# A change to a kernel

A Trainium2 kernel in raw Bass. Each change is traced through the code before it is run; then its result is given, and at the end why.

## The inputs

From the reference program:

~~~python
D_MODEL = 2048
BATCH = 1
SEQ = 512
DEPTH = 1
DEC_BATCH = 8
DEC_SEQ = 1
PAST_LEN = 4096
PAGE_SIZE = 128
MIX_WIDTH = D_MODEL
POOL_WIDTH = D_MODEL // 4
POOL_WINDOWS = (2, 4, 8, 16)
POOL_GROUPS = len(POOL_WINDOWS)
POOL_GROUP_DIM = POOL_WIDTH // POOL_GROUPS
POOL_STATE = max(POOL_WINDOWS) - 1
CONV_WIDTH = D_MODEL // 4
CONV_K = 3
ATT_WIDTH = MIX_WIDTH - POOL_WIDTH - CONV_WIDTH
HEAD_DIM = 128
N_HEADS = ATT_WIDTH // HEAD_DIM
D_FF = ((8 * D_MODEL // 3 + 255) // 256) * 256
FFN_K = 3
QBLOCK = 128
EPS = 1e-6
D_IN = POOL_WIDTH + 3 * CONV_WIDTH + 3 * ATT_WIDTH + N_HEADS
kernel_name = "hybrid_pool_conv_fox_step"
_drawn_inputs = setup_inputs
def setup_inputs(seed: int = 0) -> dict:
    key = jax.random.key(seed)
    ks = jax.random.split(key, 32)
    f32 = jnp.float32
    n_pages = PAST_LEN // PAGE_SIZE
    n_used = DEC_BATCH * n_pages
    n_pool = n_used + max(1, n_used // 4)
    nrm = lambda k, shape: jax.random.normal(k, shape, f32)
    perm = jax.random.permutation(ks[0], n_pool)[:n_used]
    page_table = perm.reshape(DEC_BATCH, n_pages).astype(jnp.int32)
    return {
        "x_prompt": nrm(ks[1], (BATCH, SEQ, D_MODEL)),
        "x_sample": nrm(ks[2], (DEC_BATCH, DEC_SEQ, D_MODEL)),
        "cache_k": nrm(ks[3], (DEPTH, n_pool, PAGE_SIZE, N_HEADS, HEAD_DIM)),
        "cache_v": nrm(ks[4], (DEPTH, n_pool, PAGE_SIZE, N_HEADS, HEAD_DIM)),
        "cache_logf": jax.nn.log_sigmoid(2.5 + nrm(ks[5], (DEPTH, n_pool, PAGE_SIZE, N_HEADS))),
        "state_pool": nrm(ks[6], (DEPTH, DEC_BATCH, POOL_STATE, POOL_WIDTH)),
        "state_conv": nrm(ks[7], (DEPTH, DEC_BATCH, CONV_K - 1, CONV_WIDTH)),
        "state_ffn": nrm(ks[8], (DEPTH, DEC_BATCH, FFN_K - 1, D_FF)),
        "page_table": page_table,
        "norm1_g": 1.0 + 0.05 * nrm(ks[9], (DEPTH, D_MODEL)),
        "w_in": nrm(ks[10], (DEPTH, D_MODEL, D_IN)) * D_MODEL ** -0.5,
        "b_f": jax.random.uniform(ks[11], (DEPTH, N_HEADS), f32, 1.0, 4.0),
        "pool_w": nrm(ks[12], (DEPTH, POOL_GROUPS, POOL_GROUP_DIM, POOL_GROUP_DIM)) * POOL_GROUP_DIM ** -0.5,
        "pool_scale": 1.0 + 0.05 * nrm(ks[13], (DEPTH, POOL_WIDTH)),
        "conv_w": nrm(ks[14], (DEPTH, CONV_K, CONV_WIDTH)) * CONV_K ** -0.5,
        "q_norm_g": 1.0 + 0.05 * nrm(ks[15], (DEPTH, HEAD_DIM)),
        "k_norm_g": 1.0 + 0.05 * nrm(ks[16], (DEPTH, HEAD_DIM)),
        "out_norm_g": 1.0 + 0.05 * nrm(ks[17], (DEPTH, MIX_WIDTH)),
        "w_o": nrm(ks[18], (DEPTH, MIX_WIDTH, D_MODEL)) * MIX_WIDTH ** -0.5,
        "norm2_g": 1.0 + 0.05 * nrm(ks[19], (DEPTH, D_MODEL)),
        "w_up": nrm(ks[20], (DEPTH, D_MODEL, 2 * D_FF)) * D_MODEL ** -0.5,
        "ffn_conv_w": nrm(ks[21], (DEPTH, FFN_K, D_FF)) * FFN_K ** -0.5,
        "ffn_conv_b": 0.02 * nrm(ks[22], (DEPTH, D_FF)),
        "w_down": nrm(ks[23], (DEPTH, D_FF, D_MODEL)) * D_FF ** -0.5,
    }
def setup_inputs(seed=0):
    import zlib
    import numpy as np
    out = dict(_drawn_inputs(seed))
    spreads = {}
    factors = {'pool_scale': 2.98, 'ffn_conv_b': 7.335}
    for name, (base, spread) in spreads.items():
        noise = np.random.default_rng([zlib.crc32(name.encode()), seed]).standard_normal(out[name].shape)
        drawn = base * np.exp(spread * noise) if base else spread * noise
        out[name] = __import__('jax').numpy.asarray(drawn.astype(out[name].dtype))
    for name, factor in factors.items():
        out[name] = (out[name] * factor).astype(out[name].dtype)
    return out
~~~

## The kernel

This version passes the check below. Parts that the changes do not touch are left out, as marked.

~~~python
import concourse.bass as bass
import numpy as np
from concourse import mybir
from contextlib import ExitStack
F32 = mybir.dt.float32
F32R = mybir.dt.float32r
I32 = mybir.dt.int32
ALU = mybir.AluOpType
ACT = mybir.ActivationFunctionType
AX = mybir.AxisListType
P = 128
D_MODEL = 2048
SEQ = 512
DEC = 8
T = SEQ + DEC
# ... lines 16 to 18 left out
PAST = 4096
PAGES = PAST // P
# ... lines 21 to 24 left out
KT = D_MODEL // P
# ... lines 26 to 36 left out
RING = 4
# ... lines 38 to 44 left out
def page_slots():
    keys, values, k_end, v_end = {}, {}, [], []
    for n in range(DEC * PAGES):
        keys.setdefault(KEY0 + n // K_RATE, []).append(n)
    for r in range(DEC):
        k_end.append(KEY0 + (PAGES * (r + 1) - 1) // K_RATE)
    at = 0
    for r in range(DEC):
        at = max(at, k_end[r] + 4)
        done = 0
        while done < PAGES:
            rate = ((2 if at % 2 == 0 else 0) if at < CHUNKS else (2 if at % 3 else 0) if at < k_end[-1] else
                    (4 if at % 2 == 0 else 2))
            take = min(rate, PAGES - done)
            if take:
                values[at] = [r * PAGES + done + i for i in range(take)]
            done += take
            at += 1
        v_end.append(at - 1)
    return keys, values, k_end, v_end
KEYS, VALUES, K_END, V_END = page_slots()
OUT0 = TAIL + 3
OUT_CHUNKS = 32
SLOTS = OUT0 + OUT_CHUNKS
LAST = V_END[-1]
assert LAST + 4 < SLOTS
# ... lines 71 to 82 stand in the diff
MISC = sorted({s + d for s in K_END for d in (1, 2, 4)} | {s + 1 for s in V_END})
MISC_N = {s: n + 1 for n, s in enumerate(MISC)}
def tile_at(t):
    return T_Q + t if t < 8 else t - 8 + ((t - 8) // 16) * 8
class Count:
    def __init__(self, sem):
        self.sem, self.base, self.n = sem, 0, 0
    def inc(self, ins):
        ins.then_inc(self.sem, 1)
        self.n += 1
        return ins
    def value(self):
        return self.base + self.n
    def loop(self, i, start, per):
        self.base, self.n = i * per + start, 0
    def after(self, value):
        self.base, self.n = value, 0
def hybrid_layer_kernel(nc, a, o):
    ctx = ExitStack()
    with ctx:
        def sb(name, shape, dt=F32):
            return ctx.enter_context(nc.sbuf_tensor("t_" + name, shape, dt))
        def sem(name):
            return ctx.enter_context(nc.semaphore(name))
# ... lines 107 to 114 left out
        kring = r1[:, 0:RING * 1024].rearrange("p (s n) -> p s n", s=RING)
        vring = r1[:, KT * T - RING * 1024:KT * T].rearrange("p (s n) -> p s n", s=RING)
# ... lines 117 to 126 left out
        ident = sb("ident", [P, P])
# ... lines 128 to 134 left out
        ptr = sb("ptr", [1, DEC * PAGES], I32)
        pti = sb("pti", [P, 2], I32)
        fraw = sb("fraw", [P, KT, HEADS])
        S = sb("S", [P, PAGES, HEADS])
        pr = sb("pr", [P, PAGES, HEADS])
# ... lines 140 to 162 left out
        with nc.sbuf_tensor("t_work", [P, 8192], F32) as work:
# ... lines 164 to 185 left out
        ps = ctx.enter_context(nc.psum_tensor("ps", [P, 8, 512], F32))
# ... lines 187 to 196 left out
        xs_loaded, x_full, x_moved_act, x_moved_dve, x_spilled = sems(
            "x_sample_loaded x_transposed x_moved_by_act x_moved_by_dve x_spilled")
# ... lines 199 to 213 left out
        k_loaded = [sem(f"k_page_loaded{j}") for j in range(RING)]
        v_loaded = [sem(f"v_page_loaded{j}") for j in range(RING)]
        k_used, v_used = sems("k_page_used v_page_used")
# ... lines 217 to 233 left out
        h_sq, h_sum, h_ln, h_rs, h_cm, h_bias, h_qk, h_S, h_mx, h_e, h_ri, h_pn, h_pT, h_pC, h_O, h_done = sems(
            "head_squares_ready head_squares_summed head_log_ready head_rstd_ready head_decays_ready head_biases_full "
            "head_qk_normed head_scores_full head_max_ready head_exp_ready head_sum_inverted head_probs_ready "
            "head_probs_transposed head_probs_copied head_out_full head_out_ready")
        h_rowsF, h_rowsC = sems("head_rows_full head_rows_copied")
        x_sq, x_sum, x_tot, x_log, x_rb, x_tmp, x_hi, x_lo = sems(
            "mix_square_ready mix_square_summed mix_totals_full mix_log_ready mix_rstd_ready mix_scaled_ready "
            "mix_head_ready mix_rest_ready")
        y_norm = sem("sample_norm_step")
        res_loaded, x2_ready, x2_moved = sems("residual_loaded x2_ready x2_moved")
        ws_full, ws_kept, ws_tr = sems("sample_out_full sample_out_kept sample_out_transposed")
        g_states, g_tr, g_stT, g_cur, g_kept, g_cv, g_silu, g_h, g_hi, g_lo, g_half = sems(
            "ffn_states_loaded ffn_states_full ffn_states_ready ffn_columns_ready a_kept conv_ready "
            "silu_ready hidden_ready hidden_head hidden_rest down_tile_full")
        g_t0, g_t1, g_lo_own = sems("tap0_done tap1_done hidden_slot_free")
        z_full, z_ffn, z_act, z_rows, z_rows_act = sems(
            "out_full ffn_rows_full ffn_rows_copied out_rows_ready out_rows_ready_act")
        z_stored = sem("out_stored")
        states_copied = sem("states_copied")
        w_in_v = a["w_in"].rearrange("l (k p) n -> p (l k) n", p=P)
        w_o_v = a["w_o"].rearrange("l (k p) n -> p (l k) n", p=P)
        w_up_v = a["w_up"].rearrange("l (k p) n -> p (l k) n", p=P)
        w_down_v = a["w_down"].rearrange("l (k p) n -> p (l k) n", p=P)
        k_pages = a["cache_k"].rearrange("l g t h d -> (l g) t (h d)")
# ... lines 258 to 263 stand in the diff
        (Q_SQ, Q_TOT, Q_RED, Q_LOG, Q_RS, Q_X, Q_E0, Q_E1, Q_E2, Q_E3, Q_OUT, Q_ROWS, Q_HSQ, Q_SUM, Q_HLOG,
         Q_HRS, Q_DONE, QO_SQ, QO_TOT, QO_RS, QO_N) = range(1, 22)
        PRIME = RING
        (Y_SQ, Y_TOT, Y_RED, Y_LOG, Y_RS, Y_N, YA_SQ, YA_TOT, YA_RED, YA_LOG, YA_RS, YA_N, Y_O1, Y_O2, Y_O3, Y_OUT,
         Y_COLS, Y2_SQ, Y2_TOT, Y2_RED, Y2_LOG, Y2_RS, Y2_N, Y2_HI, Y2_LO) = range(1, 26)
        def step(eng, count, ins):
            count.inc(ins)
            eng.wait_ge(count.sem, count.value())
        lgv = work[0:HEADS, 2048:2048 + T]
        fz = work[0:HEADS, 7168:7168 + T]
        fn = work[0:HEADS, 2568:2568 + T]
        Pc = work[:, 2048:4096].rearrange("p (c n) -> p c n", c=2)
        lfE = work[:, 0:2048].rearrange("p (c h t) -> p c h t", c=2, h=HEADS)
        ub = auxW[:, 0:2112].rearrange("p (g t) -> p g t", g=POOL_G)
        shA, shB = auxW[:, 2112:2640], auxW[:, 2640:3168]
        pooled = auxW[:, 3168:3688]
        strow = auxW[0:120, 3688:4200]
        cstrow = auxW[0:16, 4200:4712]
        poolw = auxW[:, 4712:5224].rearrange("p (g d) -> p g d", g=POOL_G)
        stT = auxW[:, 5224:5704].rearrange("p (g b) -> p g b", g=POOL_G)
        cstT = auxW[:, 5704:5768].rearrange("p (g b) -> p g b", g=CONV_T)
        rows1 = auxW[0:16, 5768:6792]
        rows2 = auxW[0:16, 6792:7816]
        c3 = auxH[:, 0:2 * 1536].rearrange("p (s c t) -> p s c t", s=2, c=3)
# ... lines 288 to 306 left out
        def head_slot(s):
            return divmod(s - HEAD0, HSTEP) if HEAD0 <= s < TAIL else None
        def pool_slot(s):
            g, j = divmod(s - MIX0, 3)
            return g if j == 0 and 0 <= g < POOL_G else None
        def conv_slot(s):
            g, j = divmod(s - MIX0 - 1, 3)
# ... lines 314 to 341 left out
        def _(pool):
            cst = Count(const_ready)
            cst.inc(pool.memset(ident[:, :], 0.0))
# ... lines 345 to 351 left out
            cst.inc(pool.affine_select(out=ident[:, :], in_=ident[:, :], compare_op=ALU.not_equal, fill=1.0,
# ... lines 353 to 358 left out
            tv = tri.rearrange("p (a c) -> p a c", c=PAGES)
            cst.inc(pool.affine_select(out=tv, in_=tv, compare_op=ALU.is_ge, fill=0.0, base=PAGES - 1,
                                       pattern=[[PAGES, P // PAGES], [0, PAGES]], channel_multiplier=-1))
# ... lines 362 to 365 left out
            pool.dma_start(scrx.rearrange("k p t -> p k t"), xT).then_inc(x_spilled, 16)
# ... lines 367 to 370 left out
            sv = sel.rearrange("p (a c) -> p a c", c=PAGES)
            cst.inc(pool.affine_select(out=sv, in_=sv, compare_op=ALU.is_equal, fill=0.0, base=0,
                                       pattern=[[-1, DEC], [0, PAGES]], channel_multiplier=1))
            assert cst.value() == N_CONST + 2, cst.value()
            for c in range(2):
                pool.indirect_dma_start(lf[:, c, :], None, lf_pages,
                                        bass.IndirectOffsetOnAxis(ap=pti[:, c:c + 1], axis=0)).then_inc(e_loaded, 16)
            pool.dma_start(o["pool_sample"][0, :, 0:POOL_STATE - 1, :],
                           a["state_pool"][0, :, 1:POOL_STATE, :]).then_inc(states_copied, 16)
            pool.dma_start(o["conv_sample"][0, :, 0:1, :], a["state_conv"][0, :, 1:2, :]).then_inc(states_copied, 16)
            pool.dma_start(o["ffn_sample"][0, :, 0:1, :], a["state_ffn"][0, :, 1:2, :]).then_inc(states_copied, 16)
            pool.wait_ge(f_cum, 1)
            pool.dma_start(scrc, fn[:, 0:SEQ]).then_inc(f_stored, 16)
            pool.wait_ge(f_kept, 2)
            pool.dma_start(o["logf_prompt"][0, 0].rearrange("(j p) h -> p j h", p=P), lfT[:, :, :]).then_inc(f_stored, 16)
            pool.dma_start(o["logf_sample"][0, :, 0, :], lfS[:, :]).then_inc(f_stored, 16)
            def sample_stores():
                for n, (dst, src) in enumerate(((o["k_sample"][0, :, 0].rearrange("b h d -> b (h d)"), krs),
                                                (o["v_sample"][0, :, 0].rearrange("b h d -> b (h d)"), vrs),
                                                (o["pool_prompt"][0, 0], rows1[0:POOL_STATE, 0:512]),
                                                (o["pool_sample"][0, :, POOL_STATE - 1, :], rows1[0:DEC, 512:1024]),
                                                (o["conv_prompt"][0, 0], rows2[0:2, 0:512]),
                                                (o["conv_sample"][0, :, 1, :], rows2[0:DEC, 512:1024]))):
                    pool.wait_ge(r_copied, n + 1)
                    pool.dma_start(dst, src).then_inc(r_stored, 16)
            def value_loads(pages):
                pages = [n for n in pages if V_PLACES[n][0] < RING]
                numbers = [pool.value_load(ptr[0:1, n:n + 1], min_val=0, max_val=N_POOL - 1) for n in pages]
# ... lines 399 to 406 stand in the diff
                    sample_stores()
            for i in range(RING):
                pool.wait_ge(v_used, DEC * PAGES + i + 1)
                pool.dma_start(vring[:, i, :], w_o_v[:, 10 + i // 2, 1024 * (i % 2):1024 * (i % 2 + 1)])\
                    .then_inc(v_loaded[i], 16)
            pool.wait_ge(z_act, 3)
            for b in range(DEC):
                pool.dma_start(o["ffn_sample"][0, b, 1, :].rearrange("(t n) -> t n", n=P),
                               astrows[:, b, :]).then_inc(states_copied, 16)
            for j in range(2):
                pool.dma_start(o["ffn_prompt"][0, 0, j, :].rearrange("(t n) -> t n", n=P),
                               astrows[:, DEC + j, :]).then_inc(states_copied, 16)
            pool.wait_ge(states_copied, 16 * 13)
            pool.wait_ge(f_stored, 48)
            pool.wait_ge(r_stored, 96)
        @block.sync
        def _(sp):
            sp.dma_start(xr[0:DEC, 3, :], a["x_sample"].rearrange("b t d -> (b t) d")).then_inc(xs_loaded, 16)
            xp = a["x_prompt"].rearrange("b (j p) d -> (b j) p d", p=P)
            for j in range(3):
                sp.dma_start(xr[:, j, :], xp[j]).then_inc(x_loaded[j], 16)
            pv = stg[:, :, :].rearrange("p a b -> p (a b)")
            def rows(lo, n, ap):
                at, row = (0, lo) if lo < P else (lo // P, lo % P)
# ... lines 431 to 439 left out
            for j in range(2):
                rows(P + j * FT, FT, a["ffn_conv_w"][0, j].rearrange("(k p) -> k p", p=P))
            rows(2 * P, FT, a["ffn_conv_w"][0, 2].rearrange("(k p) -> k p", p=P))
            rows(2 * P + FT, FT, a["ffn_conv_b"][0].rearrange("(k p) -> k p", p=P))
            sp.dma_start(bf[:, :], a["b_f"].rearrange("l h -> h l"),
                         allow_slow_non_contiguous=True).then_inc(small_loaded, 16)
            sp.dma_start(ptr[:, :], a["page_table"].rearrange("(o b) g -> o (b g)", o=1)).then_inc(small_loaded, 16)
            sp.dma_start(pti[:, :], a["page_table"].rearrange("(c b) g -> (b g) c", c=2),
                         allow_slow_non_contiguous=True).then_inc(small_loaded, 16)
            sp.dma_start(qg8, a["q_norm_g"].broadcast_to([DEC, HD])).then_inc(small_loaded, 16)
            sp.wait_ge(x_full, 1)
            sp.dma_start(xr[:, 3, :], xp[3]).then_inc(x_loaded[3], 16)
            sp.dma_start(fraw[:, :, :], w_in_v[:, :, T_F * P:T_F * P + HEADS]).then_inc(f_loaded, 16)
            def load_raw(n, slot, source, col, k=KT, width=2 * P):
                if n >= 2:
                    sp.wait_ge(w_lo, n * 4 - 4)
                if R_O + 2 <= n <= R_F + 1:
                    sp.wait_ge(ws_full, n - R_O - 1)
                sp.dma_start(wraw[:, slot, :].rearrange("p (k n) -> p k n", k=k),
                             source[:, :, bass.ds(col, width)]).then_inc(w_loaded[slot], 16)
            for n in range(2):
                load_raw(n, n, w_in_v, (T_Q + 4 + 2 * n) * P)
            for n in range(2):
                sp.wait_ge(q_step, Q_E0 + n)
# ... lines 464 to 473 stand in the diff
            sp.dma_start(scrq, qrows).then_inc(q_stored, 16)
            sp.wait_ge(n_lo, KT)
            sp.wait_ge(x_spilled, 16)
            def load_q(r):
                if r >= 2:
                    sp.wait_ge(k_used, (r - 1) * PAGES + PRIME)
                sp.dma_start(qcur[r % 2], scrq[r:r + 1, :].broadcast_to([P, HEADS * HD])).then_inc(q_loaded[r % 2], 16)
            def weights(s):
                n, late = divmod(s + 7, 4)
                if late == 0 and 3 <= n < R_O:
                    t = 2 * n
                    load_raw(n, n % 2, w_in_v, tile_at(t) * P)
            sp.wait_ge(q_stored, 16)
            load_q(0)
            load_q(1)
            for s in range(KEY0, SLOTS):
                weights(s)
                for r in range(2, DEC):
                    if s == K_END[r - 1] - 4:
                        load_q(r)
                if s in (HEAD0 + 14, HEAD0 + 18):
                    m = (s - HEAD0 - 14) // 4
                    if m == 0:
                        sp.wait_ge(r_stored, 96)
                        sp.wait_ge(p_y, 2 * POOL_G)
                        sp.wait_ge(v_done, CONV_T)
                    load_raw(R_O + m, m, w_o_v, 2 * m * P)
                if s == TAIL:
                    sp.wait_ge(k_used, DEC * PAGES + PRIME)
                    sp.wait_ge(v_used, V_WIDE + 1 + PRIME)
                    res = scrx.rearrange("k p t -> p k t")
                    sp.dma_start(xT[:, 0:8, 0:SEQ], res[:, 0:8, 0:SEQ]).then_inc(res_loaded, 16)
                    sp.dma_start(work[:, 4096:7168].rearrange("p (k t) -> p k t", k=6),
                                 res[:, 8:14, 0:SEQ]).then_inc(res_loaded, 16)
                    sp.dma_start(xS, res[:, :, SEQ:T]).then_inc(res_loaded, 16)
                if s == OUT0 + 1:
                    sp.wait_ge(x_lo, KT)
                    sp.dma_start(work[:, 0:2 * SEQ].rearrange("p (k t) -> p k t", k=2),
                                 res[:, 14:16, 0:SEQ]).then_inc(res_loaded, 16)
# ... lines 513 to 519 stand in the diff
                    b, _, held = V_PLACES[n]
                    if held < 0:
# ... lines 522 to 529 stand in the diff
                if s == OUT0 + 26:
                    load_raw(R_F, 0, w_up_v, 0)
            def out_rows(k):
                return w_o_v[:, k:k + 2, :]
            sp.wait_ge(w_lo, 4 * R_F)
            sp.wait_ge(ws_full, 8)
            sp.dma_start(wraw[:, 1, :].rearrange("p (k n) -> p k n", k=2), out_rows(8)).then_inc(w_loaded[1], 16)
            sp.wait_ge(v_used, DEC * PAGES + PRIME)
            sp.dma_start(strows, a["state_ffn"].rearrange("l b j (t n) -> t (l b j) n", n=P)).then_inc(g_states, 16)
            sp.wait_ge(w_lo, 4 * R_F + 4)
            sp.dma_start(wraw[:, 0, :].rearrange("p (k n) -> p k n", k=2), out_rows(12)).then_inc(w_loaded[0], 16)
            sp.wait_ge(y_norm, Y_O1)
            sp.dma_start(wraw[:, 1, :].rearrange("p (k n) -> p k n", k=2), out_rows(14)).then_inc(w_loaded[1], 16)
            sp.wait_ge(x2_ready, KT + 1)
            sp.dma_start(xT[:, 8:14, 0:SEQ], work[:, 4096:7168].rearrange("p (k t) -> p k t", k=6)).then_inc(x2_moved, 16)
            sp.dma_start(xT[:, 14:16, 0:SEQ], work[:, 0:2 * SEQ].rearrange("p (k t) -> p k t", k=2)).then_inc(x2_moved, 16)
            sp.wait_ge(y_norm, Y_O3)
            load_raw(R_F + 1, 1, w_up_v, D_FF)
            def down(i, n, slot, m):
                sp.wait_ge(w_lo, n * 4 - 4)
                rows_ = w_down_v[:, bass.ds(i * FG, FG), 1024 * m:1024 * (m + 1)]
                sp.dma_start(wraw[:, slot, :].rearrange("p (k n) -> p k n", k=FG), rows_).then_inc(w_loaded[slot], 16)
            def ffn_body(i, more):
                n = i * 6 + R_F
# ... lines 554 to 578 left out
        def _(pe):
            def mm(out, lhsT, rhs, start=True, stop=True):
                return pe.matmul(out, lhsT, rhs, start=start, stop=stop)
            def tr(out, in_, n):
                return pe.transpose(out, in_, ident[0:n, 0:n])
# ... lines 584 to 587 left out
            for k in range(KT):
                last = tr(ps[:, 6, k * DEC:(k + 1) * DEC], xr[0:DEC, 3, k * P:(k + 1) * P], DEC)
            last.then_inc(x_full, 1)
            pe.wait_ge(q_step, Q_SQ)
            mm(ps[:, 6, P:2 * P], ones[:, :], sqx).then_inc(q_step, 1)
            for i in range(16):
                j, g = divmod(i, 4)
# ... lines 595 to 598 left out
                for k in range(4):
                    last = tr(ps[:, i % 4, k * P:(k + 1) * P], xr[:, j, (4 * g + k) * P:(4 * g + k + 1) * P], P)
# ... lines 601 to 603 left out
            tr(ps[:, 7, 0:66], pv[0:66, 0:P], 66)
            tr(ps[:, 7, 66:154], pv[0:88, P:2 * P], 88)
            tr(ps[:, 7, 154:242], pv[0:88, 2 * P:3 * P], 88).then_inc(par_full, 1)
            def norm(group):
                lo, hi, _, _ = norm_groups[group]
                pe.wait_ge(n_sum, norm_first[group] + hi - lo)
                for c in range(2 if group == 0 else 1):
                    w = HALF if group == 0 else SEQ
                    last = mm(ps[:, 4 + c, 0:w], ones[:, :], sumsq[group][:, c * w:(c + 1) * w])
                last.then_inc(n_full, 1)
            def sample_q(n):
# ... lines 615 to 617 left out
                for k in range(KT):
                    lane = 32 * (k % 4)
                    last = mm(ps[lane:lane + DEC, 7 - n // 2, 256 * (n % 2):256 * (n % 2 + 1)], xsn[:, k, :],
# ... lines 621 to 627 left out
            def f_part(k):
# ... lines 629 to 631 left out
                for c in range(2):
                    last = mm(ps[0:HEADS, 4 + c, 0:HALF], fraw[:, k, :], stg[:, k % 2, c * HALF:(c + 1) * HALF],
                              k == 0, k == KT - 1)
                last.then_inc(f_full, 1)
                if k == 6:
                    pe.wait_ge(q_step, Q_OUT)
                    for c in range(2):
                        last = mm(ps[0:DEC, 6 + c, :], lane8[:, :], osbq[:, c * 512:(c + 1) * 512])
                    last.then_inc(q_step, 1)
            def products(s, u, kt):
# ... lines 642 to 644 left out
                for w, x in ((block_h, xh), (block_h, xl), (block_l, xh)):
                    for b in range(2):
                        last = mm(ps[:, 2 * u + b, 0:HALF], w, x[:, kt, b * HALF:(b + 1) * HALF],
# ... lines 648 to 654 left out
                    if before is not None:
                        before(kt)
                    pe.wait_ge(n_lo, normed + kt + 1)
                    if kt % 8 == 0:
                        pe.wait_ge(w_lo, g + 2 * us[-1] + half + 1)
                    for u in us:
                        last = products(2 * u + half, u, kt)
                        if u == 0 and kt == 7:
                            last.then_inc(w_used, 1)
                last.then_inc(w_used, 2 * len(us) - 1)
            def chunk(g, c, t, u, half):
                if half == 0:
                    pe.wait_ge(acc_free[u % 2], t)
                pe.wait_ge(w_lo, g + (c + 1))
                for k in range(8):
                    last = products(c % 4, u % 2, 8 * half + k)
                last.then_inc(w_used, 1)
            def tile(t):
                for half in range(2):
                    chunk(0, 2 * t + half, t // 2 + 1, t, half)
            def biases_full(ns):
                pe.wait_ge(e_bias, 1)
                for i in ns:
                    if i >= 2:
# ... lines 679 to 685 stand in the diff
                pe.wait_ge(f_cum, 1)
                for j in range(4):
                    tr(ps[:, 4, j * HEADS:(j + 1) * HEADS], lgv[:, j * P:(j + 1) * P], HEADS)
                tr(ps[0:DEC, 4, 64:72], lgv[:, SEQ:T], HEADS).then_inc(f_cols, 1)
            def tails():
                pe.wait_ge(f_kept, 2)
                pe.wait_ge(e_scan, 1)
                pe.wait_ge(const_ready, N_CONST + 2)
                for c in range(2):
                    mm(ps[:, 5, c * HEADS:(c + 1) * HEADS], tri[:, :], Pc[:, c, 1024 - HEADS:1024], True, False)
                    last = mm(ps[:, 5, c * HEADS:(c + 1) * HEADS], sel[:, c * P:(c + 1) * P], lfS[:, :], False, True)
# ... lines 697 to 703 stand in the diff
                    last = mm(ps[lane:lane + HEADS, 4, :], Eb[:, r * PAGES + p, :], buf[:, c * 512:(c + 1) * 512],
                              p < 2, p >= PAGES - 2)
                last.then_inc(v_used, 1)
            def value_pages(pages):
                for n in pages:
                    r, p = divmod(n, PAGES)
                    if p == 0:
                        pe.wait_ge(c_p, r + 1)
                        if r:
                            pe.wait_ge(o_rows, r)
                        else:
                            pe.wait_ge(o_zero, 1)
                    value_page(r, p)
            def misc(s):
                if s not in MISC_N:
                    return
                if MISC_N[s] > 1:
                    pe.wait_ge(m_read, MISC_N[s] - 1)
                if s - 1 in K_LAST:
                    pe.wait_ge(c_mx, K_LAST[s - 1] + 1)
                    last = tr(ps[0:HEADS, 7, 0:P], mx8[:, :], P)
                if s - 2 in K_LAST:
                    pe.wait_ge(c_dg, K_LAST[s - 2] + 1)
                    last = mm(ps[:, 7, P:P + HEADS], ones[0:HEADS, :], diag[:, :])
                if s - 4 in K_LAST:
                    pe.wait_ge(c_ps, K_LAST[s - 4] + 1)
                    last = mm(ps[:, 7, 136:144], ones[:, :], ps8[:, :])
                if s - 1 in V_LAST:
                    pe.wait_ge(o_rows, V_LAST[s - 1] + 1)
                    for h in range(HEADS):
                        last = mm(ps[:, 7, 144 + h:145 + h], osb[:, (h % 4) * P:(h % 4 + 1) * P], quad[:, h:h + 1])
                last.then_inc(m_written, 1)
            def states():
# ... lines 737 to 739 left out
                for g in range(POOL_G):
                    tr(ps[:, 0, g * 120:(g + 1) * 120], strow[:, g * P:(g + 1) * P], 120)
                    last = tr(ps[:, 1, g * 16:(g + 1) * 16], cstrow[:, g * P:(g + 1) * P], 16)
                last.then_inc(p_tr, 1)
                pe.wait_ge(s_sq, 1)
                mm(ps[:, 6, 0:64], ones[:, :], sm[:, :, :].rearrange("p h b -> p (h b)")).then_inc(s_sum, 1)
            def sample_rows(n):
                src = ((lambda h: kSn[:, h, :]), (lambda h: projS[:, T_V + h, :]))[n]
                if n == 0:
                    pe.wait_ge(s_pd, 1)
                    mm(ps[:, 6, 64:128], ones[:, :], t3p).then_inc(s_sc, 1)
# ... lines 751 to 753 left out
                for h in range(HEADS):
                    last = tr(ps[0:DEC, h // 4, (h % 4) * P:(h % 4 + 1) * P], src(h), P)
                last.then_inc(r_full, 1)
            def state_rows(n):
                if n == 0:
                    pe.wait_ge(r_copied, 2)
                    for g in range(POOL_G):
                        last = tr(ps[0:POOL_STATE, 0, g * P:(g + 1) * P], ub[:, g, 528 - POOL_STATE:528], P)
                    last.then_inc(r_full, 1)
                    for g in range(POOL_G):
                        last = tr(ps[0:DEC, 1, g * P:(g + 1) * P], projS[:, T_U + g, :], P)
                    last.then_inc(r_full, 1)
                else:
                    pe.wait_ge(r_copied, 4)
                    pe.wait_ge(v_done, CONV_T)
                    for j in range(CONV_T):
                        last = tr(ps[0:2, 0, j * P:(j + 1) * P], zl4[:, 2 * j:2 * j + 2], P)
                    last.then_inc(r_full, 1)
                    for j in range(CONV_T):
                        last = tr(ps[0:DEC, 1, j * P:(j + 1) * P], zs4[:, DEC * j:DEC * (j + 1)], P)
                    last.then_inc(r_full, 1)
            def pool_mix(g):
# ... lines 776 to 778 left out
                mm(ps[:, 2, :], poolw[:, g, :], pooled[:, 0:SEQ])
                mm(ps[:, 3, 0:DEC], poolw[:, g, :], pooled[:, SEQ:T]).then_inc(p_mm, 1)
            def rows_of(h, n):
# ... lines 782 to 787 left out
                for j in range(4):
                    last = tr(ps[:, 3, j * P:(j + 1) * P], qkv[h % 2][:, 2 - n, j * P:(j + 1) * P], P)
                last.then_inc(h_rowsF, 1)
            def head(h, stage):
# ... lines 792 to 794 left out
                if stage == 1:
# ... lines 796 to 801 left out
                    mm(ps[:, 6, :], ones[:, :], sqs[b][:, 0, :])
                    mm(ps[:, 2, :], ones[:, :], sqs[b][:, 1, :]).then_inc(h_sum, 1)
                if stage == 2:
                    pe.wait_ge(h_cm, h + 1)
                    pe.wait_ge(h_ln, h + 1)
                    for i in range(4):
                        s = scores_ps(i)
                        mm(s, ones[0:HEADS, :], cmh[:, 0:(i + 1) * P], True, False)
                        last = mm(s[:, i * P:(i + 1) * P], ident[:, :], cmask[:, :], False, False)
                    last.then_inc(h_bias, 1)
                if stage == 3:
                    pe.wait_ge(h_qk, h + 1)
                    for i in range(4):
                        last = mm(scores_ps(i), qkv[b][:, 0, i * P:(i + 1) * P], qkv[b][:, 1, 0:(i + 1) * P], False, True)
                    last.then_inc(h_S, 1)
                    rows_of(h, 1)
                if stage == 5:
                    pe.wait_ge(h_pn, h + 1)
                    pe.wait_ge(h_e, h + 1)
                    for i in range(4):
                        for k in range(i + 1):
                            last = tr(scores_ps(i)[:, k * P:(k + 1) * P], probs2[i][:, k * P:(k + 1) * P], P)
                        last.then_inc(h_pT, 1)
                if stage == 6:
                    pe.wait_ge(h_pC, 4 * h + 4)
                    pe.wait_ge(h_rowsC, 2 * h + 2)
                    for k in range(4):
                        last = mm(ps[:, 6, k * P:SEQ], vrow[b][:, k * P:(k + 1) * P], pT[:, k, k * P:SEQ], k == 0, k == 3)
                    last.then_inc(h_O, 1)
            def out_chunk(c, at, pages):
                t, half = divmod(c, 2)
# ... lines 833 to 838 left out
                for k in range(8):
# ... lines 840 to 844 left out
                    for w, x in ((block_h, xh), (block_h, xl), (block_l, xh)):
                        last = mm(ps[:, 2 * u, :], w, x[:, kt, 0:SEQ], kt == 0 and w is block_h and x is xh,
# ... lines 847 to 849 left out
                    if k == at:
                        value_pages(pages)
            def sample_out(n):
# ... lines 853 to 857 left out
                for k in range(8):
                    lane = 32 * (k % 4)
                    last = mm(ps[lane:lane + DEC, 5, 0:256], gS[:, k * DEC:(k + 1) * DEC],
                              wraw[:, n % 2, 256 * k:256 * (k + 1)], k < 4, k >= 4)
                last.then_inc(ws_full, 1)
            def sample_out_columns(n):
                pe.wait_ge(ws_kept, n + 1)
                for j in range(2):
                    at = (2 * n + j) * DEC
                    last = mm(ps[:, 6, at:at + DEC], wtmp[:, j * P:(j + 1) * P], lane8[:, :])
                last.then_inc(ws_tr, 1)
            def sample_out_attention(k0, rows):
                for k in (k0, k0 + 1):
                    for c in range(4):
                        last = mm(ps[32 * c:32 * c + DEC, 5, :], gS[:, k * DEC:(k + 1) * DEC], rows(k - k0, c),
                                  k == 8, k == KT - 1)
                return last
            def mix_totals(gs):
                for g in gs:
# ... lines 877 to 881 left out
                    mm(ps[:, g, :], ones[:, :], msum[g]).then_inc(x_tot, 1)
            for s in range(2, SLOTS):
                late = VALUES.get(s, [])
# ... lines 885 to 903 left out
                if s == 16:
                    pe.wait_ge(q_step, QO_SQ)
                    mm(ps[:, 6, 0:64], ones[:, :], sm[:, :, :].rearrange("p h b -> p (h b)")).then_inc(q_step, 1)
# ... lines 907 to 920 left out
                if s == TAIL:
# ... lines 922 to 924 left out
                    mm(ps[:, 3, 0:64], ones[:, :], sqS[:, 0:64]).then_inc(y_norm, 1)
                if s == TAIL + 1:
                    mix_totals((2,))
                if s == LAST + 2:
                    pe.wait_ge(y_norm, YA_SQ)
                    mm(ps[:, 3, 64:128], ones[:, :], sqS[:, 64:128]).then_inc(y_norm, 1)
# ... lines 931 to 935 left out
            def first_ffn_tiles(g):
                def between(u, kt):
                    if (u, kt) == (0, 1):
# ... lines 939 to 942 left out
                        for i in range(RING):
                            pe.wait_ge(v_loaded[i], 16 * (V_LOADS[i] + 1))
                        sample_out_attention(10, lambda k, c: vring[:, 2 * k + c // 2, 512 * (c % 2):512 * (c % 2 + 1)])\
# ... lines 946 to 954 left out
                    if (u, kt) == (0, 13):
                        pe.wait_ge(y_norm, Y_OUT)
                        for t in range(KT):
                            last = mm(ps[:, 7, 256 + t * DEC:256 + (t + 1) * DEC], osb[:, (t % 4) * P:(t % 4 + 1) * P],
                                      ident[:, 32 * (t // 4):32 * (t // 4) + DEC])
                        last.then_inc(y_norm, 1)
                    if (u, kt) == (1, 0):
                        pe.wait_ge(y_norm, Y2_SQ)
                        mm(ps[:, 3, 0:P], ones[:, :], sqS).then_inc(y_norm, 1)
                        pe.wait_ge(g_states, 16)
                        for s in range(2 * DEC):
                            last = tr(ps[:, 6 + s // 11, (s % 11) * FT:(s % 11 + 1) * FT], strows[:, s, :], FT)
                        last.then_inc(g_tr, 1)
                for b in range(2):
                    if b:
                        pe.wait_ge(y_norm, Y2_LO)
                    for u in range(2):
# ... lines 972 to 974 left out
                        for kt in range(KT):
# ... lines 976 to 979 left out
                            c, k = divmod(kt, 8)
                            block_h = wh[:, 2 * u + c, k * P:(k + 1) * P]
                            block_l = wl[:, 2 * u + c, k * P:(k + 1) * P]
                            for w, x in ((block_h, xh), (block_h, xl), (block_l, xh)):
                                last = mm(ps[:, 2 * u + b, 0:HALF], w, x[:, kt, b * HALF:(b + 1) * HALF],
# ... lines 985 to 991 left out
            def down(i, c0, t0, after=None):
                g = i * 24 + 4 * R_F
                for c in range(8):
# ... lines 995 to 997 left out
                    for m in range(2):
                        pe.wait_ge(acc_free[m], i * 12 + (t0 + c + 1))
                        for k in range(FG):
# ... lines 1001 to 1003 left out
                            for w, x in ((block_h, hh), (block_h, hl), (block_l, hh)):
                                for b in range(2):
                                    last = mm(ps[:, 2 * m + b, 0:HALF], w, x[:, k, b * HALF:(b + 1) * HALF],
# ... lines 1007 to 1010 left out
            def out_quarter(q):
                for j in range(OUT_BLOCKS):
# ... lines 1013 to 1018 left out
                    for k in range(4):
                        last = tr(ps[0:size, 4 + n % 4, k * P:(k + 1) * P], xT[:, 4 * q + k, j * P:j * P + size], P)
# ... lines 1021 to 1027 left out
            for s in range(DEC + 2):
                last = tr(ps[0:FT, 4 + s // 4, (s % 4) * P:(s % 4 + 1) * P], ast[:, s, :], P)
# ... lines 1030 to 1035 left out
        def _(act):
# ... lines 1037 to 1044 left out
            for i in range(0, 16, 2):
                j, g = divmod(i, 4)
# ... lines 1047 to 1049 left out
            def square(t, dst):
                act.activation(dst, xT[:, bass.ds(t, 1), :], ACT.Square).then_inc(n_sq, 1)
# ... lines 1052 to 1090 left out
            def raw_chunk(c, down):
# ... lines 1092 to 1094 left out
                m, half = divmod(q, 2)
# ... lines 1096 to 1240 left out
            for s in range(SLOTS):
# ... lines 1242 to 1251 left out
                for n in {9: (0, 1), 10: (2, 3)}.get(s, ()):
                    act.wait_ge(e_full, n + 1)
                    c, h = divmod(4 * n, HEADS)
# ... lines 1255 to 1323 left out
                if s in V_LAST:
                    r = V_LAST[s]
                    act.wait_ge(v_used, (r + 1) * PAGES + PRIME)
# ... lines 1327 to 1329 left out
                if s - 3 in K_LAST:
                    r = K_LAST[s - 3]
                    act.wait_ge(c_sub, r + 1)
                    probs = Eb[:, r * PAGES:(r + 1) * PAGES, :]
# ... lines 1334 to 1383 left out
        def _(dve):
# ... lines 1385 to 1389 left out
            dve.sem_inc(k_used, PRIME)
# ... lines 1391 to 1396 left out
            dve.tensor_reduce(lane8[:, :], ident[:, :].rearrange("p (j m) -> p m j", j=4)[:, 0:DEC, :], AX.X, ALU.add)
            dve.wait_ge(q_step, Q_TOT)
            dve.tensor_reduce(rsx, ps[:, 6, P:2 * P].rearrange("p (k b) -> p b k", k=KT), AX.X, ALU.add).then_inc(q_step, 1)
            for i in range(1, 16, 2):
                j, g = divmod(i, 4)
# ... lines 1402 to 1441 left out
            def raw_chunk(c, down):
# ... lines 1443 to 1445 left out
                m, half = divmod(q, 2)
# ... lines 1447 to 1493 left out
                        last = dve.tensor_tensor_scan(out=P4[:, n, :, h], data0=lf4[:, n, :, h],
                                                      data1=lf4[:, n, :, h], initial=0.0,
                                                      op0=ALU.add, op1=ALU.bypass)
                last.then_inc(e_scan, 1)
            def page_biases():
                dve.wait_ge(e_tail, 1)
                step(dve, seq, dve.tensor_copy(tot[:, :, :], ps[:, 5, 0:16].rearrange("p (c h) -> p c h", c=2)))
                for n in range(2):
                    for h in range(HEADS):
                        last = dve.tensor_scalar(lfE[:, n, h, :], P4[:, n, :, h], -1.0, tot[:, n, h:h + 1],
                                                 ALU.mult, ALU.add)
                last.then_inc(e_bias, 1)
            def value_lanes():
                dve.wait_ge(e_kept, 4)
                lanes = ident[:, :].rearrange("p (a b m) -> p b m a", a=2, b=2)
                for c in range(2):
                    dve.tensor_reduce(quad[:, 4 * c:4 * c + 4], lanes[:, c, 4 * c:4 * c + 4, :], AX.X, ALU.add)
                dve.memset(ps[:, 4:6, :], 0.0).then_inc(o_zero, 1)
            def own_q(j):
                if j == 0:
                    dve.wait_ge(tile_kept, 8)
                    tt(sm, projS[:, T_Q:T_Q + HEADS, :], projS[:, T_Q:T_Q + HEADS, :], ALU.mult).then_inc(q_step, 1)
                else:
                    dve.wait_ge(q_step, QO_RS)
# ... lines 1518 to 1524 stand in the diff
                for h in range(HEADS):
                    last = dve.tensor_tensor_reduce(
                        out=junk[:, h * HD:(h + 1) * HD], in0=kring[:, p % RING, h * HD:(h + 1) * HD],
                        in1=qcur[r % 2][:, h * HD:(h + 1) * HD], scale=SCALE, scalar=0.0, op0=ALU.mult, op1=ALU.add,
                        accum_out=S[:, p, h:h + 1])
                last.then_inc(k_used, 1)
            def softmax(s):
                if s - 1 in K_LAST:
                    r = K_LAST[s - 1]
                    dve.wait_ge(k_used, r * PAGES + (PAGES + PRIME))
                    scored = Eb[:, r * PAGES:(r + 1) * PAGES, :]
                    tt(scored, S[:, :, :], scored, ALU.add).then_inc(c_se, 1)
                    dve.wait_ge(c_se, r + 1)
                    dve.tensor_reduce(mx8[:, :], scored.rearrange("p g h -> p h g"), AX.X, ALU.max).then_inc(c_mx, 1)
                last = None
                if s - 1 in MISC_N:
                    dve.wait_ge(m_written, MISC_N[s - 1])
                if s - 2 in K_LAST:
                    last = dve.tensor_reduce(mx1[:, :], ps[0:HEADS, 7, 0:P], AX.X, ALU.max)
                if s - 3 in K_LAST:
                    r = K_LAST[s - 3]
                    last = dve.tensor_copy(maxall[:, r:r + 1, :], ps[:, 7:8, P:P + HEADS])
                if s - 5 in K_LAST:
# ... lines 1548 to 1555 left out
                if s - 2 in K_LAST:
                    dve.tensor_scalar(diag[:, :], ident[0:HEADS, 0:HEADS], mx1[:, :], None, ALU.mult).then_inc(c_dg, 1)
                if s - 3 in K_LAST:
                    r = K_LAST[s - 3]
                    scored = Eb[:, r * PAGES:(r + 1) * PAGES, :]
                    tt(scored, scored, maxall[:, r:r + 1, :].broadcast_to([P, PAGES, HEADS]),
                       ALU.subtract).then_inc(c_sub, 1)
                if s - 4 in K_LAST:
                    r = K_LAST[s - 4]
                    dve.wait_ge(c_p, r + 1)
                    dve.tensor_reduce(ps8[:, :], Eb[:, r * PAGES:(r + 1) * PAGES, :].rearrange("p g h -> p h g"), AX.X, ALU.add).then_inc(c_ps, 1)
# ... lines 1567 to 1635 left out
            def prompt_head(h, stage):
                b = h % 2
                if stage == 0:
# ... lines 1639 to 1642 left out
                    dve.tensor_scalar(cmh, crow, ident[0:HEADS, h:h + 1], -1.0, ALU.mult, ALU.mult).then_inc(h_cm, 1)
# ... lines 1644 to 1715 left out
            for s in range(SLOTS):
# ... lines 1717 to 1725 left out
                kp = [divmod(n, PAGES) for n in KEYS.get(s, [])]
# ... lines 1727 to 1802 left out
            def conv(i, tile, n, u):
# ... lines 1804 to 1808 left out
                dve.tensor_copy(ast[:, 0:DEC, bass.ds(i * 4 + tile, 1)], A[:, 514:522].unsqueeze(2))
                dve.tensor_copy(ast[:, DEC:DEC + 2, bass.ds(i * 4 + tile, 1)], A[:, 512:514].unsqueeze(2)).then_inc(g_kept, 1)
# ... lines 1811 to 1821 left out
            def group_constants(i):
                dve.tensor_copy(fcur, fw[:, :, bass.ds(i * FG, FG)])
                dve.tensor_copy(stcur, stfT[:, :, bass.ds(i * FG, FG)]).then_inc(g_cur, 1)
# ... lines 1825 to 1888 left out
~~~

## The check

Each version is built for the chip and then run in the instruction-level simulator with its race detector on. The run must end, and the outputs must be finite and agree with the reference within bounds. A version can fail by a data race, a semaphore race, a deadlock, NaN or inf, wrong values, a read of memory that it has not written, or a refusal by the build. The simulator fills memory that was never written with NaN and refuses most reads of bytes that still belong to an earlier tile.

## Change 1, to the kernel above

~~~diff
--- before.py
+++ after.py
@@ -71,12 +71,13 @@
 def value_places():
     slot_of = {n: s for s, pages in VALUES.items() for n in pages}
     places, held, loads = [], {}, [0] * RING + [DEC * PAGES // RING] * RING
-    for n in range(DEC * PAGES):
+    for n in range(0, DEC * PAGES, 2):
         b = n % (2 * RING if K_END[-1] < slot_of[n] < TAIL else RING)
-        loads[b] += 1
-        places.append((b, loads[b], held.get(b, -1)))
-        held[b] = n
-    return places, max(held.get(b, -1) for b in range(RING, 2 * RING)), loads
+        for i in range(2):
+            loads[b + i] += 1
+            places.append((b + i, loads[b + i], held.get(b, -1)))
+        held[b] = n + 1
+    return places, max(held.get(b, -1) for b in range(RING, 2 * RING, 2)), loads
 V_PLACES, V_WIDE, V_LOADS = value_places()
 K_LAST = {s: r for r, s in enumerate(K_END)}
 V_LAST = {s: r for r, s in enumerate(V_END)}
@@ -258,6 +259,10 @@
         v_pages = a["cache_v"].rearrange("l g t h d -> (l g) t (h d)")
         lf_pages = a["cache_logf"].rearrange("l g t h -> (l g) (t h)")
         N_POOL = k_pages.shape[0]
+        def rows_of_page(pages, g):
+            return pages[bass.ds(g, 1), :, :].rearrange("a (q j) n -> (a q) j n", j=2)
+        def half_page(ring, b):
+            return ring[64 * (b % 2):64 * (b % 2) + 64, b - b % 2:b - b % 2 + 2, :]
         R_Q, R_IN, R_O, R_F = 0, 4, 20, 28
         T_IN, T_O, T_FF = 8, 40, 56
         N_CONST = 26
@@ -399,8 +404,7 @@
                 for n, g in zip(pages, numbers):
                     b, _, held = V_PLACES[n]
                     pool.wait_ge(v_used, held + 1 + PRIME)
-                    pool.dma_start(vring[:, b, :],
-                                   v_pages[bass.ds(g, 1), :, :].rearrange("a p n -> (a p) n")).then_inc(v_loaded[b], 16)
+                    pool.dma_start(half_page(vring, b), rows_of_page(v_pages, g)).then_inc(v_loaded[b], 16)
             for s in range(SLOTS):
                 value_loads(VALUES.get(s, []))
                 if s == MIX0 + 12:
@@ -464,10 +468,9 @@
                 load_raw(n, n, w_in_v, (T_Q + 2 * n) * P)
             def number(n):
                 return sp.value_load(ptr[0:1, bass.ds(n, 1)], min_val=0, max_val=N_POOL - 1)
-            def page(ring, pages, loads, used, g, r, p):
-                sp.wait_ge(used, r * PAGES + (p + 1))
-                sp.dma_start(ring[:, p % RING, :],
-                             pages[bass.ds(g, 1), :, :].rearrange("a p n -> (a p) n")).then_inc(loads[p % RING], 16)
+            def key_load(g, n):
+                sp.wait_ge(k_used, n + 2 - n % 2)
+                sp.dma_start(half_page(kring, n % RING), rows_of_page(k_pages, g)).then_inc(k_loaded[n % RING], 16)
             sp.wait_ge(small_loaded, 64)
             load_raw(2, 0, w_in_v, (T_Q + 4) * P)
             sp.wait_ge(q_step, Q_DONE)
@@ -513,7 +516,7 @@
                 kp = KEYS.get(s, [])
                 kg = [number(n) for n in kp]
                 for n, g in zip(kp, kg):
-                    page(kring, k_pages, k_loaded, k_used, g, *divmod(n, PAGES))
+                    key_load(g, n)
                 vp = [n for n in VALUES.get(s, []) if V_PLACES[n][0] >= RING]
                 vg = [number(n) for n in vp]
                 for n, g in zip(vp, vg):
@@ -522,8 +525,7 @@
                         sp.wait_ge(k_used, DEC * PAGES + PRIME)
                     else:
                         sp.wait_ge(v_used, held + 1 + PRIME)
-                    sp.dma_start(kring[:, b - RING, :],
-                                 v_pages[bass.ds(g, 1), :, :].rearrange("a p n -> (a p) n")).then_inc(k_loaded[b - RING], 16)
+                    sp.dma_start(half_page(kring, b - RING), rows_of_page(v_pages, g)).then_inc(k_loaded[b - RING], 16)
                 n, late = divmod(s - OUT0 + 6, 4)
                 if late == 0 and 2 <= n < 8:
                     load_raw(R_O + n, n % 2, w_o_v, 2 * n * P)
@@ -679,7 +681,10 @@
                         pe.wait_ge(e_kept, i - 1)
                     for n in range(4):
                         c, h = divmod(4 * i + n, HEADS)
-                        last = tr(ps[:, 4 + i % 2, n * P:(n + 1) * P], lfE[:, c, h, :], P)
+                        for j in range(2):
+                            for b in range(2):
+                                last = mm(ps[64 * b:64 * b + 64, 4 + i % 2, n * P + j:(n + 1) * P:2],
+                                          lfE[:, c, h, j::2], ident[:, b::2])
                     last.then_inc(e_full, 1)
             first_tiles(0, 1, 0, (0,), f_part)
             def logf_columns():
@@ -697,7 +702,9 @@
                 last.then_inc(e_tail, 1)
             def value_page(r, p):
                 b, load, _ = V_PLACES[r * PAGES + p]
-                pe.wait_ge((v_loaded + k_loaded)[b], 16 * load)
+                if p % 2 == 0:
+                    for i in range(2):
+                        pe.wait_ge((v_loaded + k_loaded)[b + i], 16 * load)
                 buf = vring[:, b, :] if b < RING else kring[:, b - RING, :]
                 for c in range(2):
                     lane = 32 * (2 * (p % 2) + c)
@@ -1518,7 +1525,9 @@
                     dve.scalar_tensor_tensor(qS, projS[:, T_Q:T_Q + HEADS, :], par[:, QG:QG + 1], sm,
                                              ALU.mult, ALU.mult).then_inc(q_step, 1)
             def key_page(r, p):
-                dve.wait_ge(k_loaded[p % RING], r * (16 * PAGES // RING) + 16 * (p // RING + 1))
+                if p % 2 == 0:
+                    for i in range(2):
+                        dve.wait_ge(k_loaded[p % RING + i], r * (16 * PAGES // RING) + 16 * (p // RING + 1))
                 dve.wait_ge(k_used, r * PAGES + (p + PRIME))
                 if p == 0:
                     dve.wait_ge(q_loaded[r % 2], 16 * (r // 2 + 1))
~~~

### Trace

1. Hunks, in order.
   - `value_places` assigns places in pairs: `b`, `b+1`, a shared `held`, and `V_WIDE` over buffers 4 and 6.
   - `rows_of_page` and `half_page` are new access patterns.
   - Pool value loads write `half_page(vring, b)` and increment `v_loaded[b]`.
   - `page` becomes `key_load`, which writes `kring`, waits on `k_used` and increments `k_loaded`.
   - The SP call site changes, and the wide value loads go into `kring` halves.
   - Bias transposes into PSUM banks 4 and 5 become four strided matmuls per (c, h).
   - `value_page` and `key_page` wait on two semaphores, at even `p` only.

2. Shapes of a load. `rows_of_page` takes [1, 128, 1024] to [64, 2, 1024] with token = 2q+j. The group (a q) merges because a has size 1. `half_page(ring, 1)` is partitions 64:128, slots 0:2, also [64, 2, 1024]. The partition comes from dim 0 on the SBUF side, and the slot dim steps 1024 elements inside a row. That respects the Trainium skill's page on DMA, which warns only about later dims that step whole partitions. The shapes match and dtypes are equal.

3. What each slot now holds. For even n with b = n%4, slot b+j holds, at partition 64β+q, token 2q+j of page n+β. Pages 0 and 1 fill slots 0 and 1; pages 254 and 255 use slots 2 and 3. The two DMAs of a pair write disjoint partition halves, so they need no order between them.

4. Do the biases follow that layout? The matmul computes out[q, m] = sum over k of `lfE[k, c, h, 2q+j]` * `ident[k, b+2m]` = lfE of page 2m+b, token 2q+j. It is written to partition 64b+q, column n*128+j+2m. Column 2m+j therefore has page 2m+b, token 2q+j at partition 64b+q. Sample: column 5 (m=2, j=1), partition 64+10 gives page 5, token 21; slot 5%4=1 at partition 74 holds page 4+1, token 21. They agree. The last column, 127 (m=63, j=1), partition 127, gives page 127, token 127, likewise consistent.

5. Scores and values. `S[:, p, h]` comes from `kring[:, p % RING]`, and softmax adds it to `Eb` columns of the same index. Maximum and sum run over all partitions and columns of one request, so a permutation inside a pair is harmless: a pair never crosses a request, since 32 is even. `value_page` multiplies `Eb[:, r*PAGES+p, :]` by buffer `b` of column p, whose permutation is the same. `tri`, `sel` and `tot` act on page rows before the transpose, so they remain valid.

6. Are the new matmuls legal? The stationary operand is [128, 64] fp32 with step 2, the moving one [128, 64], and the output is 64 partitions at start 0 or 64, 64 columns stepped by 2, inside one bank. All 512 columns on 128 partitions are covered by 4×2×2 writes. Each has start=True and nothing accumulates across them. The Trainium skill's PSUM page says the flag clears bits and not data, so earlier columns survive; `sample_out_columns` relies on the same. Bias sums are finite, so the zero products add nothing. `e_full` is on the last matmul, and matmuls complete in order. `ident[:, b::2]` reads the full identity already used by 128-wide transposes.

7. Could those start flags damage an open group in bank 4 or 5? Value accumulation there begins only after `pe.wait_ge(o_zero, 1)`, and the memset follows `dve.wait_ge(e_kept, 4)`. The bias tiles are finished by then.

8. Key reuse. `k_used` is primed with 4, so page m done means value m+5. Pair (n, n+1) overwrites pages n-4 and n-3, needing n+2. `key_load` waits `n + 2 - n % 2`: page 0 waits 2, page 2 waits 4, both already met; pages 4 and 5 wait 6, meaning page 1 done; pages 100 and 101 wait 102, page 97 done; pages 254 and 255 wait 256, page 251 done. Both halves are protected.

9. Key arrival. At even p, `key_page` waits `k_loaded[p % RING]` and its neighbour. For r=1, p=2: semaphores 2 and 3 at 128+16=144, which is nine loads of pages 2, 6, ..., 34 and 3, 7, ..., 35. The odd page then reads slot p+1 with both DMAs already awaited on the same engine. A next load on either semaphore is issued only after the pair is consumed, so increments of two loads never mix.

10. Can DVE stall on page p+1 while SP is held before issuing it? That depends on the slot grouping, `KEY0 + n // K_RATE`. With an even rate both pages are issued back to back, and their joint wait equals what the old odd page required. `K_RATE` is in lines left out; its parity and the placing of DVE's raw chunks cannot be read. No printed line shows a cycle: page n-3 needs only loads issued earlier. The question stays open only for an odd rate.

11. Value pairs against `VALUES`. The rates are 0, 2 or 4, `PAGES` is 32, so `done` is always even and a pair shares a slot. Hence the choice of `b` from `slot_of[n]` holds for both, and Pool or SP gets both. In narrow mode pages 4 and 5 have held=1 and wait `v_used` >= 6, page 1 done given the prime of 4. First loads have held=-1, waiting for 4, the prime.

12. Wide mode. b = n%8 is even; buffers 4..7 start their load counts at 64, continuing `k_loaded` after 64 key loads each, so the first wait is 16*65=1040. With held<0 SP waits `DEC * PAGES + PRIME`=260, all keys consumed. Afterwards the wait uses held+1, the odd page, so both halves are free. `V_WIDE` over 4 and 6 gives the last odd page, and the reload of `xT` at TAIL waits on it.

13. Value arrival and the tail. `value_page` waits for both buffers at even p, and PE order carries this to odd p. Return from wide to narrow uses the recorded `held`. The final `w_o` loads into whole slot i wait `DEC * PAGES + i + 1`, that is page 252+i done. That is the page index reading slot i in narrow mode, and its column reads both halves. The PE wait `16 * (V_LOADS[i] + 1)` counts per buffer correctly.

14. Names and leftovers. `page` is gone and its only printed callers are replaced; `number` remains. No space is added.

15. Weighing. Permutation, counts and reuse waits all close. The riskiest new access is the odd-page DMA, which writes into the neighbour's slot as well; `sp.wait_ge(k_used, n + 2 - n % 2)` and the paired `held = n + 1` close it. The residual risk is the unseen `K_RATE` and builder acceptance of the stepped PSUM output. The forecast is a pass.

Verdict before the run: it passes the check (chance of passing: 87 in 100).

### Result

The version failed with a data race.

~~~text
RaceCondition: Single-core race (core 0)
WRITE(t_r1) without proper synchronization with prior op READ(t_r1) that updates x_spilled to 16, but this WRITE only waited on x_spilled >= 0. Both are SDMA packets (numbered per (queue, engine) ring, over the whole run, in the order their producers registered them): prior is packets on SWDGE queue 0 (qPoolDynamic) engines 0,1,2,3,4,5,6,7,8,9,10,11,12,13,14,15 (#0 on engine 0); current is packets on SWDGE queue 0 (qPoolDynamic) engines 0,1,2,3,4,5,6,7,8,9,10,11,12,13,14,15 (#9 on engine 0): the two DMAs spray these bytes over their engines differently (or the simulator does not know which eng [cut]
Prior Instruction I-86 :  PL DMACopy wait:S[x_moved_by_dve]>=8 out=[dt.float32@scr_x_set:[[520, 128], [66560, 16], [1, 520]]] in=[dt.float32@t_r1_set:[[8320, 128], [520, 16], [1, 520]]] queue=qPoolDynamic mode=Copy oob_is_err=True cce_op=AluOpType.bypass single_packet=False ant_dge_precooked=False  update:S[x_spilled]+=16
Current Instruction I-129 :  PL DMACopy out=[dt.float32@t_r1_set+4224:[[8320, 64], [1, 2048]], R64[Pool_bcreg0_lo:Pool_bcreg0_hi]] in=[dt.float32@in_cache_v_set:R[Pool_tmp_127][[2048, 64], [1, 2048]], R64[Pool_bcreg0_lo:Pool_bcreg0_hi]] queue=qPoolDynamic mode=Copy oob_is_err=True cce_op=AluOpType.bypass single_packet=False ant_dge_precooked=False  update:S[v_page_loaded0]+=16
~~~

## Trying a fix

The READ is the spill of `xT` from `t_r1` into `scrx`, 128 partitions, counted to 16 on `x_spilled`. The WRITE is page 0's value load into `t_r1+4224`, where `vring` begins (16*520 - 4*1024), and it waited on `x_spilled >= 0`. Both are on Pool's queue; the message is cut at the spray. The old load covered 128 partitions like the spill, so each packet's write followed the read of the same bytes in one ring. `half_page(vring, b)` makes it 64 partitions, so the same bytes go through other engines, and nothing orders those. `held` is -1, so only the prime of `v_used` is awaited. The repair must supply the spill's completion: one wait before the value loads covers them all. SP already has `sp.wait_ge(x_spilled, 16)` before its key loads.

~~~diff
--- before.py
+++ after.py
@@ -406,4 +406,5 @@
                     pool.wait_ge(v_used, held + 1 + PRIME)
                     pool.dma_start(half_page(vring, b), rows_of_page(v_pages, g)).then_inc(v_loaded[b], 16)
+            pool.wait_ge(x_spilled, 16)
             for s in range(SLOTS):
                 value_loads(VALUES.get(s, []))
~~~

Pool now issues no half-page write before all 16 increments of the spill have landed, so every engine's read is over. The spill was issued earlier by Pool itself and needs nothing that comes after the wait, so no deadlock arises. Later reuse is guarded by `v_used` and `k_used`, with both loads of a pair awaited. What remains is a fault the early race hid, in the strided bias matmuls or the unseen `K_RATE`. Chance of passing: 86 in 100.

The patched version passed the check.

The run bears out the cause: one Pool wait ends the race, and no second fault shows behind it. The patch cures it and keeps the whole change; the patched version was not run on a chip. It holds Pool's first value loads behind the whole spill, columns below 4224 included.

## Why change 1 failed

Within one ring, a later packet's write comes after an earlier packet's read, and this likely protected the first value loads before the change. Across engines nothing is ordered; the Trainium skill's DMA page leaves only the completion semaphore for that.

The wait is a cure. On a chip the order is missing too, so the spilled residual could be corrupted. Whether timing would ever expose it, with other waits in between, is not run.

The trace in hindsight. Step 11 is where it was missed: "First loads have held=-1, waiting for 4, the prime." That was taken as sufficient without asking what `t_r1` held before the first value page. Steps 8, 12 and 13 traced page loads against earlier pages, and what is loaded after the last pages, but never the first value loads against the earlier spill of `xT`.

Step 2 checked that the 64-partition shape was legal but not that the partition count also bears on the spray over engines. Its words "warns only about later dims that step whole partitions" are too narrow as well: the same page also warns of patterns that run past the tensor's end and of DMAs that rely on a shared queue for order.

Step 15's "Permutation, counts and reuse waits all close" is false for the reuse waits: the first reuse of the spilled bytes had none. The step also named the odd-page DMA as the riskiest access; I-129 has no partition offset and increments `v_page_loaded0`, so the reported write is an even page's first load.

These counts hold on recount: 144 after nine loads in step 9, 1040 = 16*65 in step 12, and page 252+i for the final loads in step 13. The bias permutation of step 4 and the wide-mode waits also stand, and the patched version keeps them.

To carry over. When a change alters the partition count or shape of a DMA, list the earlier DMAs that touch those bytes, and check that a completion wait orders each pair. Only a write after an earlier read may rest on ring order instead, and only while both DMAs still carry the same bytes on the same ring. Include the buffer's previous use before the first ring load.
